# A change to a kernel

A Trainium2 kernel in Tile. Each change is traced through the code before it is run; then its result is given, and at the end why.

## The inputs

From the reference program:

~~~python
D_MODEL = 1024
BATCH = 1
SEQ = 256
DEPTH = 1
DEC_BATCH = 1
DEC_SEQ = 1024
PAST_LEN = 512
GRID_W = 64
D_MIX = D_MODEL
CHUNK = 128
N_DIR = 2
EPS = 1e-6
SSD_INNER = D_MIX // 2
SSD_HEAD_DIM = 64
SSD_HEADS = SSD_INNER // SSD_HEAD_DIM
SSD_GROUPS = 2
SSD_STATE = 128
SSD_CONV = 5
SSD_CONV_DIM = SSD_INNER + 2 * SSD_GROUPS * SSD_STATE
SGU_DIM = D_MIX // 4
SGU_HEADS = 4
SGU_HEAD_DIM = SGU_DIM // SGU_HEADS
S5_DIM = D_MIX // 4
S5_GROUP_CH = 16
S5_GROUPS = S5_DIM // S5_GROUP_CH
S5_STATE = 64
D_FF = 4 * D_MODEL
OFF_Z = 0
OFF_XBC = OFF_Z + SSD_INNER
OFF_DT = OFF_XBC + SSD_CONV_DIM
OFF_SGU = OFF_DT + N_DIR * SSD_HEADS
OFF_S5 = OFF_SGU + 2 * SGU_DIM
IN_DIM = OFF_S5 + S5_DIM
kernel_name = 'hybrid_ssd_sgu_s5_diffusion_step'
_first_inputs = setup_inputs
_narrow_inputs = setup_inputs
~~~

The reference program's inputs, by name, type and shape:

~~~text
x_prompt: float32 [1, 256, 1024]
x_sample: float32 [1, 1024, 1024]
state_ssd: float32 [1, 1, 2, 8, 64, 128]
state_s5_re: float32 [1, 1, 2, 16, 64]
state_s5_im: float32 [1, 1, 2, 16, 64]
c: float32 [1, 1024]
c_ctx: float32 [1024]
ada_w: float32 [1, 1024, 6144]
ada_b: float32 [1, 6144]
norm1_g: float32 [1, 1024]
norm2_g: float32 [1, 1024]
w_in: float32 [1, 1024, 2320]
ssd_conv_w: float32 [1, 5, 1024]
ssd_conv_b: float32 [1, 1024]
ssd_dt_bias: float32 [1, 2, 8]
ssd_a_log: float32 [1, 2, 8]
ssd_d: float32 [1, 8]
ssd_norm_g: float32 [1, 512]
sgu_norm_g: float32 [1, 256]
sgu_w: float32 [1, 4, 128, 128]
sgu_b: float32 [1, 4, 128]
s5_lambda_re: float32 [1, 2, 16, 64]
s5_lambda_im: float32 [1, 2, 16, 64]
s5_log_dt: float32 [1, 2, 16]
s5_b_re: float32 [1, 16, 64, 16]
s5_b_im: float32 [1, 16, 64, 16]
s5_c_re: float32 [1, 16, 16, 64]
s5_c_im: float32 [1, 16, 16, 64]
s5_d: float32 [1, 256]
s5_glu_w: float32 [1, 256, 256]
s5_glu_b: float32 [1, 256]
w_out: float32 [1, 1024, 1024]
ffn_w1: float32 [1, 1024, 4096]
ffn_w2: float32 [1, 4096, 1024]
final_norm_g: float32 [1024]
~~~

## The kernel

This version passes the check below. Parts that the changes do not touch are left out, as marked.

~~~python
import math
from contextlib import ExitStack, contextmanager
import numpy as np
import concourse.bass as bass
import concourse.tile as tile
from concourse import mybir
from concourse._compat import with_exitstack
F32 = mybir.dt.float32
F32R = mybir.dt.float32r
ACT = mybir.ActivationFunctionType
ALU = mybir.AluOpType
PSUM = bass.MemoryType.PSUM
DRAM = bass.MemoryType.DRAM
D = 1024
KD = 8
NCTX = 256
NLAT = 1024
NT = NCTX + NLAT
# ... lines 19 to 22 left out
XW = 1284
JP = 163
# ... lines 25 to 33 left out
def trunk_kernel(ctx: ExitStack, tc: tile.TileContext, I, O):
    nc = tc.nc
    V, S, G, T = nc.vector, nc.scalar, nc.gpsimd, nc.tensor
    def load(dst, src, eng=None):
        (eng or nc.sync).dma_start(out=dst, in_=src)
    def f32(ap):
        return ap.bitcast(F32)
    def tt(out, a, b, op, eng=V):
        eng.tensor_tensor(out=out, in0=a, in1=b, op=op)
    def stt(out, a, sc, b, op0, op1):
        V.scalar_tensor_tensor(out=out, in0=a, scalar=sc, in1=b, op0=op0, op1=op1)
    def act(out, in_, func, **kw):
        S.activation(out=out, in_=in_, func=func, **kw)
# ... lines 47 to 56 left out
    cst = ctx.enter_context(tc.tile_pool(name="cst", bufs=1))
    dram = ctx.enter_context(tc.tile_pool(name="dram", bufs=1, space=DRAM))
    big = ctx.enter_context(tc.tile_pool(name="big", bufs=1))
    wp = ctx.enter_context(tc.tile_pool(name="wp", bufs=2))
# ... lines 61 to 63 left out
    y_d = dram.tile([512, NT], F32, name="y_d")
# ... lines 65 to 73 left out
    pk1 = cst.tile([128, PK1_N], F32, name="pk1")
    load(pk1, I["pk1"])
    pk2 = cst.tile([128, PK2_N], F32, name="pk2")
    def field(name, pk3=None):
        t, tab = (pk1, PK1) if name in PK1 else (pk2, PK2) if name in PK2 else (pk3, PK3)
        o, shape = tab[name]
        n = int(np.prod(shape))
        v = t[:, o:o + n]
        if len(shape) == 2:
            v = v.rearrange("p (a b) -> p a b", a=shape[0])
        return v
    cT, adab, g1 = field("cT"), field("adab"), field("g1")
    g2, gf, ident, tri = field("g2"), field("gf"), field("ident"), field("tri")
    convw, convb, ssdg, sgug = field("convw"), field("convb"), field("ssdg"), field("sgug")
    glub, dtb, alog, dcol = field("glub"), field("dtb"), field("alog"), field("dcol")
    ones = cst.tile([128, 128], F32, name="ones")
    G.memset(ones, 1.0)
    epst = cst.tile([128, 1], F32, name="epst")
    G.memset(epst, EPS)
# ... lines 93 to 98 left out
    nega = cst.tile([128, 16], F32, name="nega")
    ps = ctx.enter_context(tc.tile_pool(name="ps", bufs=1, space=PSUM))
    psw = [None]
    @contextmanager
    def banks(name):
        with tc.tile_pool(name=name, bufs=1, space=PSUM) as psw[0]:
            yield
    psA = ExitStack()
    psA.enter_context(banks("psA"))
    def bank(tag, bufs=1):
        return (psw[0] if tag[0] == "w" else ps).tile([128, 512], F32, tag=tag, name=f"ps_{tag}", bufs=bufs)
    sc = cst.tile([128, 8, 32], F32, name="sc")
    V.memset(sc, 0.0)
    th = cst.tile([128, 8, 2], F32, name="thc")
    act(th, cT, ACT.Tanh, scale=0.5)
    stt(th, th, 1.0, cT, ALU.add, ALU.mult)
    V.tensor_scalar(out=sc[:, :, 0:2], in0=th, scalar1=0.5, scalar2=None, op0=ALU.mult)
    hi = [None] * 3
    lo = [None] * 3
    def big_tiles(t):
        n = TILES[t][1]
        hi[t] = big.tile([128, KD, n], F32R, tag=f"hi{t}", name=f"hi{t}")
        lo[t] = big.tile([128, KD, n], F32R, tag=f"lo{t}", name=f"lo{t}")
    def adaln(q, wtile, W=1024):
        n = W // 4
        J = n // 128
        pa = bank("ad")[:, 0:n]
        for k in range(8):
            w = wtile()
            load(w, I["ada_w"][k * 128:(k + 1) * 128, q * W:(q + 1) * W])
            for i in range(4):
                T.matmul(pa[32 * i:32 * i + 32, :], lhsT=sc[:, k, :],
                         rhs=w[:, i * n:(i + 1) * n], start=(k == 0), stop=(k == 7))
            if k < 7:
                yield
        rw = cst.tile([128, 256], F32, tag="adar", name="adar", bufs=1)[:, 0:n]
        S.copy(rw, pa)
        pt = bank("ad")[:, 0:n]
        for j in range(J):
            T.transpose(pt[:, j * 128:(j + 1) * 128], rw[:, j * 128:(j + 1) * 128], ident)
        cs = slice(q * 4 * J, (q + 1) * 4 * J)
        tt(mod[:, cs, :].rearrange("p (i j) s -> p i j s", i=4),
           pt.rearrange("p (j i z) -> p i j z", j=J, i=4)[:, :, :, 0:2],
           adab[:, cs].rearrange("p (i j) -> p i j", i=4).unsqueeze(3).to_broadcast([128, 4, J, 2]),
           ALU.add)
        yield
# ... lines 145 to 152 stand in the diff
        for j in range(nb):
            for i, q in enumerate(sq):
                T.matmul(p[:, j:j + 1], lhsT=q[:, j * 128:(j + 1) * 128], rhs=ones[:, 0:1],
                         start=(i == 0), stop=(i == len(sq) - 1))
        rstd(p[:, 0:nb], rt, d)
        p = bank(tag, bufs)
# ... lines 159 to 165 stand in the diff
        wh = wp.tile([128, 8, 128], F32R, tag="wh", name="wh", bufs=2)
        wl = wp.tile([128, 8, 128], F32R, tag="wl", name="wl", bufs=2)
        split(wh, wl, raw)
        return wh, wl
    def mm3(out, wh, wl, xh, xl, nk):
        for k in range(nk):
            T.matmul(out, lhsT=wh(k), rhs=xh(k), start=(k == 0), stop=False)
            T.matmul(out, lhsT=wh(k), rhs=xl(k), start=False, stop=False)
            T.matmul(out, lhsT=wl(k), rhs=xh(k), start=False, stop=(k == nk - 1))
    def proj_tile(t, w):
        p = bank("mm", 2)
        n = TILES[t][1]
        mm3(p[:, :n], lambda k: w[0][:, k, :], lambda k: w[1][:, k, :],
            lambda k: hi[t][:, k, :], lambda k: lo[t][:, k, :], KD)
        return p[:, :n]
    evp = ctx.enter_context(tc.tile_pool(name="evp", bufs=1))
    pcv = ctx.enter_context(tc.tile_pool(name="pcv", bufs=1))
    p1 = ctx.enter_context(tc.tile_pool(name="p1", bufs=1))
    def xbt(name, shape, dt=F32):
        return p1.tile(shape, dt, tag="xb", name=name, bufs=2)
    def cvt(name, shape, dt=F32):
        return pcv.tile(shape, dt, tag="cv", name=name, bufs=2)
    def ev(name, dt=F32):
        return evp.tile([128, 512], dt, tag="ev", name=name, bufs=7)
    BLK = [(t, o) for t in range(3) for o in range(0, TILES[t][1], 256)]
# ... lines 191 to 200 stand in the diff
        t, o = BLK[i]
        sq = []
        for j in range(4):
# ... lines 204 to 213 stand in the diff
            x = xb_[i][:, k]
            stt(x, x, gs1[:, k, s:s + 1], r, ALU.mult, ALU.mult)
            act(h, x, ACT.Identity, bias=mod[:, k, s:s + 1])
# ... lines 217 to 223 stand in the diff
            for _ in adaln(q, lambda: stage.pop(0)):
                pass
        stt(gs1, mod[:, 8:16, :], 1.0, g1.unsqueeze(2).to_broadcast([128, 8, 2]), ALU.add, ALU.mult)
    s5h0, s5dd = field("h0"), field("s5dd")
    s5rho = cst.tile([128, 16], F32, name="s5rho")
    s5fin = cst.tile([128, 2, 2, 8], F32, name="s5fin")
    def s5_tables(pool, tmp):
        def tl(name, shape=(128, 16)):
            return tmp.tile(list(shape), F32, name=name)
        R = {}
        c = pool.tile([128, 2, 8, 16], F32, name="s5c")
        bb = pool.tile([128, 2, 2, 8, 16], F32, name="bb")
        pwy = pool.tile([128, 2, 8, 2, 9], F32, name="pwy")
        pwx = pool.tile([128, 2, 8, 2, 8], F32, name="pwx")
        el = pool.tile([128, 2, 16, 17], F32, name="el")
        eh = pool.tile([128, 2, 16, 9], F32, name="eh")
        pk3 = tmp.tile([128, PK3_N], F32, name="pk3")
        load(pk3, I["pk3"])
        lre, lim, st = field("lamre", pk3), field("lamim", pk3), tl("step")
# ... lines 243 to 248 stand in the diff
        mag = tl("mag")
        act(mag, xr_, ACT.Exp)
        k = tl("kk")
        V.tensor_scalar(out=k, in0=xi, scalar1=1.0 / TWO_PI, scalar2=MAGIC, op0=ALU.mult, op1=ALU.add)
        V.tensor_scalar(out=k, in0=k, scalar1=-MAGIC, scalar2=None, op0=ALU.add)
        for cc in (PI_HI, PI_MID, PI_LO):
            stt(xi, k, -cc, xi, ALU.mult, ALU.add)
        PI_F = float(np.nextafter(np.float32(math.pi), np.float32(0)))
        V.tensor_scalar(out=xi, in0=xi, scalar1=-PI_F, scalar2=PI_F, op0=ALU.max, op1=ALU.min)
        xc = tl("xc_")
        V.tensor_scalar(out=xc, in0=xi, scalar1=math.pi / 2, scalar2=None, op0=ALU.is_gt)
        V.tensor_scalar(out=xc, in0=xc, scalar1=-TWO_PI, scalar2=math.pi / 2, op0=ALU.mult, op1=ALU.add)
        tt(xc, xc, xi, ALU.add)
        V.tensor_scalar(out=xc, in0=xc, scalar1=-PI_F, scalar2=PI_F, op0=ALU.max, op1=ALU.min)
        ph = tmp.tile([128, 2, 16], F32, name="ph")
        act(ph[:, 0], xc, ACT.Sin)
        act(ph[:, 1], xi, ACT.Sin)
        lb = tmp.tile([128, 2, 16], F32, name="lb")
        for i in range(2):
            tt(lb[:, i], ph[:, i], mag, ALU.mult)
        t1, t2 = tl("t1_"), tl("t2_")
        tt(t1, lre, lre, ALU.mult)
        tt(t2, lim, lim, ALU.mult)
        tt(t1, t1, t2, ALU.add)
        inv = tl("inv")
        V.reciprocal(out=inv, in_=t1)
        nr = tl("nr")
        V.tensor_scalar(out=nr, in0=lb[:, 0], scalar1=-1.0, scalar2=None, op0=ALU.add)
        cf = tmp.tile([128, 2, 16], F32, name="cf")
        tt(t1, nr, lre, ALU.mult)
        tt(t2, lb[:, 1], lim, ALU.mult)
        tt(t1, t1, t2, ALU.add)
        tt(cf[:, 0], t1, inv, ALU.mult)
        tt(t1, lb[:, 1], lre, ALU.mult)
        tt(t2, nr, lim, ALU.mult)
        tt(t1, t1, t2, ALU.subtract)
        tt(cf[:, 1], t1, inv, ALU.mult)
        ta = tmp.tile([128, 2, 8, 16], F32, name="ta_")
        tb = tmp.tile([128, 2, 8, 16], F32, name="tb_")
        for d in range(2):
            cfr = [cf[:, i, d * 8:(d + 1) * 8].unsqueeze(2).to_broadcast([128, 8, 16]) for i in range(2)]
            cmul(bb[:, 0, d], bb[:, 1, d], cfr[0], cfr[1], b[:, 0], b[:, 1], ta[:, 0], tb[:, 0], V)
        V.tensor_copy(out=c[:, 0], in_=c0[:, 0])
        V.tensor_scalar(out=c[:, 1], in0=c0[:, 1], scalar1=-1.0, scalar2=None, op0=ALU.mult)
        pw = tmp.tile([128, 2, 16, 9], F32, name="pw")
# ... lines 294 to 310 left out
        act(s5rho, xr_, ACT.Exp, scale=8.0)
# ... lines 312 to 316 left out
        for i in range(3):
            dst = el[:, :, :, 1] if i == 2 else u[1 + i]
            cmul(dst[:, 0], dst[:, 1], src[:, 0], src[:, 1], src[:, 0], src[:, 1], g1_, g2_, G)
            src = dst
        for tab, top in ((el, 16), (eh, 8)):
            G.memset(tab[:, 0, :, 0:1], 1.0)
            G.memset(tab[:, 1, :, 0:1], 0.0)
            if tab is eh:
                for i in range(2):
                    G.tensor_copy(out=eh[:, i, :, 1:2], in_=el[:, i, :, 16:17])
            m = 1
            while m < top:
                bc = [tab[:, i, :, m:m + 1].to_broadcast([128, 16, m]) for i in range(2)]
                cmul(tab[:, 0, :, m + 1:2 * m + 1], tab[:, 1, :, m + 1:2 * m + 1],
                     tab[:, 0, :, 1:m + 1], tab[:, 1, :, 1:m + 1], bc[0], bc[1],
                     gp1[:, :, 0:m], gp2[:, :, 0:m], G)
# ... lines 333 to 335 left out
    def s5_prep(pool, R, gp, pk, bds):
        E = G
# ... lines 338 to 349 left out
        for par in range(2):
            for i in range(2):
                S.copy(yz[i * 64:(i + 1) * 64, par, :],
                       Y[par * 64:(par + 1) * 64, i].rearrange("p d k c -> p (d k c)"))
        load(yc_d[gp], yz.rearrange("p a n -> p (a n)"), nc.scalar)
        AB = wp.tile([128, 8, 128], F32, tag="wraw", name="AB", bufs=2).rearrange("p a b -> p (a b)")
# ... lines 356 to 365 left out
        px = bank("w", 5)
        for d in range(2):
            for i in range(2):
                T.transpose(px[:, (d * 2 + i) * 128:(d * 2 + i + 1) * 128],
                            X[:, i, d].rearrange("p k c -> p (k c)"), ident)
        xT_ = pool.tile([128, 512], F32, tag="xT_", name="xT_", bufs=1)
        S.copy(xT_, px)
        load(xt_d[gp], xT_, nc.scalar)
        bd = bds[gp % 2]
        for par in range(2):
            G.tensor_copy(out=bd[par * 64:(par + 1) * 64, :, :, par * 16:(par + 1) * 16],
# ... lines 377 to 391 left out
        cmul(o[0], o[1], L[0], L[1], H[0], H[1], ea, eb, G)
        for i in range(2):
            G.tensor_copy(out=Et[:, i, :, 161:162], in_=dg(eh, i)[:, :, 8:9])
        S.copy(Et[:, :, :, 0:33], Et[:, :, :, 33:66])
        S.copy(Et[:, :, :, 162:196], Et[:, :, :, 33:67])
        load(et_d[gp], Et.rearrange("p a b c -> p (a b c)"), nc.scalar)
    def s5_taps(pool, pk, hf):
        kt = pool.tile([128, 240], F32, tag="kt", name="kt", bufs=1)
        S.copy(kt[:, 112:240], pk[:, 0:128])
        S.copy(kt[:, 0:112], pk[:, 128:240])
        tt(kt[:, 112:128], kt[:, 112:128], pk[:, 240:256], ALU.add)
        for tau in range(8):
            load(kt_d[hf * 8:(hf + 1) * 8, tau].rearrange("g c n -> g c n"), kt[:, (7 - tau) * 16:(7 - tau) * 16 + 128], nc.scalar)
    def s5_prep_all(pool, R):
        bds = [pool.tile([128, 2, 2, 32], F32, name=f"bd{i}") for i in range(2)]
        for z in bds:
            G.memset(z, 0.0)
        for hf in range(2):
            pk = bank("w", 5)
            for a in range(4):
                s5_prep(pool, R, hf * 4 + a, pk, bds)
                if a < 3:
                    yield
            s5_taps(pool, pk, hf)
            yield
    def s5_in_start(m):
        us = cvt("us", [128, 8, JP])
        for pad in (0, 33, 162):
            G.memset(us[:, :, pad:pad + 1], 0.0)
        return us
    def s5_in_tile(t, w, us):
        p = proj_tile(t, w)
        if t == 0:
            S.copy(us[:, :, 1:33], p.rearrange("p (j t) -> p t j", t=8))
        else:
            S.copy(us[:, :, 34:162].rearrange("p t (w j) -> p t w j", j=2)[:, :, :, t - 1],
# ... lines 428 to 431 left out
    def s5_main(pool, gp, s5zm):
# ... lines 433 to 443 left out
        for d in range(2):
# ... lines 445 to 450 left out
            if d == 0:
                e_ = [Et[:, i, 0, 0:JP] for i in range(2)]
            else:
                e_ = [Et[:, i, 1, 33:196][:, ::-1] for i in range(2)]
            eb_ = [z.unsqueeze(1).to_broadcast([128, 2, JP]) for z in e_]
# ... lines 456 to 473 left out
            hb = pool.tile([128, 2, JP], F32, tag="hb", name="hb", bufs=2)
            tt(ha, Gt, eb_[0], ALU.mult, G)
            tt(hb, Gt, eb_[1], ALU.mult, G)
            at = 32 if d == 0 else 1
            for par in range(2):
                rs = slice(par * 64, (par + 1) * 64)
                tt(Ht[0:64, par, :], ha[rs, 0], hb[rs, 1], ALU.subtract, G)
                tt(Ht[64:128, par, :], ha[rs, 1], hb[rs, 0], ALU.add, G)
                for i in range(2):
                    S.copy(s5fin[rs, i, d, gp:gp + 1], Ht[i * 64:(i + 1) * 64, par, at:at + 1])
            Hs.append(Ht)
        yield
        py = bank("w", 5)
        y2 = pool.tile([128, 2, 161], F32, tag="y2", name="y2", bufs=2)
        for par in range(2):
            o = py[:, par * 161:(par + 1) * 161]
# ... lines 490 to 497 left out
    def s5_glu():
        gw = ev("gw").rearrange("p (k m) -> p k m", k=2)
# ... lines 500 to 507 left out
        for m in range(2):
# ... lines 509 to 511 left out
            for t0, tn in ((0, 3), (3, 3), (6, 2)):
                pg = bank("mm", 2)[:, 0:tn * 161]
# ... lines 514 to 516 left out
                sg = ev("sg")[:, 0:tn * 161]
# ... lines 518 to 525 left out
    sguw = ev("sguw").rearrange("p (h q) -> p h q", h=4)
    load(sguw, I["sguwT"], nc.scalar)
    sgub = ev("sgub")[:, 0:256].rearrange("p (a q) -> p a q", a=2)
# ... lines 529 to 536 left out
            raw = wp.tile([128, 8, 128], F32, tag="wraw", name="wraw", bufs=2)
# ... lines 538 to 545 left out
    def vdt(c, wv):
        t = 0 if c < 2 else (1 if c < 6 else 2)
        o = c * 128 - TILES[t][0]
        p = bank("mm", 2)
        mm3(p[:, :272], lambda k: hi[t][:, k, o:o + 128], lambda k: lo[t][:, k, o:o + 128],
            lambda k: wv[k // 4][0][:, k % 4, :], lambda k: wv[k // 4][1][:, k % 4, :], KD)
        if c % 5 == 0:
            va.append(xbt("va", [128, 5, 256]))
        S.copy(va[c // 5][:, c % 5, :], p[:, 0:256])
        V.tensor_copy(out=dtr[:, c, :], in_=p[:, 256:272])
    def sgu_mix():
        for v in va:
            act(v, v, ACT.Gelu_apprx_tanh)
        for c in range(NCH):
            vq = ev("vq")[:, 0:256]
            act(vq, va[c // 5][:, c % 5, :], ACT.Square, accum_out=vss[:, c:c + 1])
        rstd(vss, vr, 256)
        for c in range(NCH):
            v = va[c // 5][:, c % 5, :]
            V.tensor_scalar(out=v, in0=v, scalar1=vr[:, c:c + 1], scalar2=None, op0=ALU.mult)
            pm = bank("mm", 2)
# ... lines 567 to 569 left out
            mx = ev("vq")[:, 0:256].rearrange("p (a b) -> p a b", a=2)
            for a in range(2):
                stt(mx[:, a, :], pm[:, a * 128:(a + 1) * 128], sgug[:, a:a + 1], sgub[:, a, :], ALU.mult, ALU.add)
# ... lines 573 to 577 left out
    def dt_chain():
        def small(name, shape):
            t_ = ev(name)[:, 0:160]
            return t_.rearrange("p (a b) -> p a b", a=shape[1])
        x = small("dtx", [128, NCH, 16])
        tt(x, dtr, dtb.unsqueeze(1).to_broadcast([128, NCH, 16]), ALU.add)
        e = small("dte", [128, NCH, 16])
        act(e, x, ACT.Abs)
        act(e, e, ACT.Exp, scale=-1.0)
        u1 = small("dtu", [128, NCH, 16])
        V.tensor_scalar(out=u1, in0=e, scalar1=1.0, scalar2=None, op0=ALU.add)
        ln = small("dtl", [128, NCH, 16])
        act(ln, u1, ACT.Ln)
        V.tensor_scalar(out=u1, in0=u1, scalar1=-1.0, scalar2=None, op0=ALU.add)
        iz = small("dtz", [128, NCH, 16])
        V.tensor_scalar(out=iz, in0=u1, scalar1=0.0, scalar2=None, op0=ALU.is_equal)
        tt(ln, ln, iz, ALU.add)
        tt(u1, u1, iz, ALU.add)
        V.reciprocal(out=u1, in_=u1)
# ... lines 597 to 602 left out
        for d in range(2):
            tt(dta[:, d, :].rearrange("p (c h) -> p c h", h=8), DTD[:, d, :].rearrange("p (c h) -> p c h", h=8),
               nega[:, d * 8:(d + 1) * 8].unsqueeze(1).to_broadcast([128, NCH, 8]), ALU.mult)
        pc = bank("ad")
# ... lines 607 to 609 left out
        S.copy(col[:, 0], pc[:, 0:80])
        act(col[:, 1], pc[:, 80:160], ACT.Copy, scale=-1.0)
        act(wdec.rearrange("p d c -> p (d c)"), pc[:, 160:320], ACT.Exp)
        tt(wdec[:, 1], wdec[:, 1], DTD[:, 1], ALU.mult)
        act(dtot.rearrange("p d c -> p (d c)"), pc[:, 320:480], ACT.Exp)
        pr = bank("ad")
        for d in range(2):
            T.matmul(pr[0:80, d * 128:(d + 1) * 128], lhsT=dta[:, d, :], rhs=tri[:, d, :], start=True, stop=True)
        rws = ev("rws")[:, 0:256].rearrange("p (d q) -> p d q", d=2)
        S.copy(rws[0:80, :, :].rearrange("p d q -> p (d q)"), pr[0:80, 0:256])
        load(rows_d.rearrange("d c q -> c d q"), rws[0:80, :, :])
    def u_slab(m):
        w = wslab(I["w_in"][:, 1552 + m * 128:1552 + (m + 1) * 128])
        for t, (t0, n) in enumerate(TILES):
            p = proj_tile(t, w)
            us = ev("ue")[:, :n]
            act(us, p, ACT.Gelu_apprx_tanh)
            load(u_d[m * 128:(m + 1) * 128, t0:t0 + n], us, nc.scalar)
    def z_slab(m):
        w = wslab(I["w_in"][:, m * 128:(m + 1) * 128])
        for t, (t0, n) in enumerate(TILES):
            p = proj_tile(t, w)
            zs = ev("ze")[:, :n]
            act(zs, p, ACT.Tanh, scale=0.5)
            stt(zs, zs, 1.0, p, ALU.add, ALU.mult)
            load(z_d[m * 128:(m + 1) * 128, t0:t0 + n], zs)
    def xbc_slab(m):
        w = wslab(I["w_in"][:, 512 + m * 128:512 + (m + 1) * 128])
        xr = cvt("xr", [128, XW + 4])
        G.memset(xr[:, 0:2], 0.0)
        G.memset(xr[:, 258:262], 0.0)
        G.memset(xr[:, 1286:1288], 0.0)
        for t, (t0, n) in enumerate(TILES):
            p = proj_tile(t, w)
            o = 2 + t0 + (4 if t else 0)
            S.copy(xr[:, o:o + n], p)
        acc = xbt("xbc", [128, XW])
        act(acc, xr[:, 0:XW], ACT.Identity, scale=cwh[:, m, 0:1], bias=cbh[:, m:m + 1])
        for j in range(1, 5):
            stt(acc, xr[:, j:j + XW], cwh[:, m, j:j + 1], acc, ALU.mult, ALU.add)
        th = xr[:, 0:XW]
        act(th, acc, ACT.Tanh)
        act(th, th, ACT.Identity, bias=ones[:, 0:1])
        tt(acc, th, acc, ALU.mult, G)
        g, a = (m // 2, m % 2) if m < 4 else (m % 2, m // 2)
        load(xbc_d[g, a], acc)
    def ssd_group(pool, g):
# ... lines 657 to 663 stand in the diff
            return t[:, d, c * 8 + g * 4:c * 8 + g * 4 + 4]
        def tok_major(xc):
            pt = bank("wa", 2)
            for a in range(3):
                T.transpose(pt[:, a * 128:(a + 1) * 128], xc[:, a], ident)
            bt = pool.tile([128, 128], F32, tag="bt", name="bt", bufs=2)
            S.copy(bt, pt[:, 256:384])
            return pt[:, 0:256].rearrange("p (h e) -> p h e", h=4), bt, pt[:, 384:512]
        def new_state(tag, bufs, d, c, px, bt, h, name):
            xw = pool.tile([128, 4, 64], F32, tag="xw", name="xw", bufs=2)
            tt(xw, px, scal(wdec, d, c).unsqueeze(2).to_broadcast([128, 4, 64]), ALU.mult, V if d else G)
            pst = bank("ws")[:, 0:256]
            T.matmul(pst, lhsT=bt, rhs=xw.rearrange("p h e -> p (h e)"), start=True, stop=True)
            hn = pool.tile([128, 256], F32, tag=tag, name=name, bufs=bufs)
            if h is None:
                S.copy(hn, pst)
            else:
                v4 = lambda z: z.rearrange("p (h e) -> p h e", h=4)
                tt(v4(hn), v4(h), scal(dtot, d, c).unsqueeze(2).to_broadcast([128, 4, 64]), ALU.mult, G)
                tt(hn, hn, pst, ALU.add)
            return hn
        def init(d, tag, bufs):
            h = pool.tile([128, 256], F32, tag=tag, name="h0", bufs=bufs)
            load(h, I["ssd0"][:, d * 512 + g * 256:d * 512 + (g + 1) * 256])
            return h
        def right():
            px, bt, _ = tok_major(chunk_xbc(1, 3))
# ... lines 691 to 697 stand in the diff
            for c in range(9, 2, -1):
                px, bt, _ = tok_major(chunk_xbc(c, 3))
                hb[c - 1] = new_state(f"hb{g}", 9, 1, c, px, bt, hb[c], "hb")
                yield
        def outputs():
            hf = None
            for c in range(NCH):
                if c == 2:
                    load(O["ssdo"][:, g * 256:(g + 1) * 256], hf)
                    hf = init(0, "hf", 2)
                xc = chunk_xbc(c, 4)
# ... lines 709 to 715 stand in the diff
                for hh in range(4):
                    act(rb[:, 1, hh], rb[:, 1, hh], ACT.Identity, bias=cbk[:, hh:hh + 1])
                    stt(rb[:, 1, hh], rb[:, 0, hh], cf[:, hh:hh + 1], rb[:, 1, hh], ALU.subtract, ALU.min)
                act(rb[:, 1], rb[:, 1], ACT.Exp)
                px, bt, pcb = tok_major(xc)
                T.matmul(pcb, lhsT=xc[:, 2], rhs=xc[:, 3], start=True, stop=True)
                cm = pool.tile([128, 2, 128], F32, tag="cm", name="cm", bufs=2)
                tt(cm, pcb.unsqueeze(1).to_broadcast([128, 2, 128]), tri[:, 0:2], ALU.mult)
                for d, E in ((0, V), (1, G)):
                    tt(rb[:, d], rb[:, 1], cm[:, d].unsqueeze(1).to_broadcast([128, 4, 128]), ALU.mult, E)
                xd = pool.tile([128, 2, 4, 64], F32, tag="xd", name="xd", bufs=2)
                tt(xd, px.unsqueeze(1).to_broadcast([128, 2, 4, 64]),
                   DTD[:, :, c * 8 + g * 4:c * 8 + g * 4 + 4].unsqueeze(3).to_broadcast([128, 2, 4, 64]), ALU.mult)
                py = bank("wb", 2)[:, 0:256].rearrange("p (a q) -> p a q", a=2)
                for a in range(2):
                    T.matmul(py[:, a, :], lhsT=diagd[:, 2 * g + a, :], rhs=xc[:, a], start=True, stop=False)
                    for d in range(2):
                        for par in range(2):
                            T.matmul(py[par * 64:(par + 1) * 64, a, :], lhsT=xd[:, d, 2 * a + par],
                                     rhs=rb[:, d, 2 * a + par], start=False, stop=(d == 1))
                hs_ = (hf, hb[c])
                dirs = [d for d in range(2) if hs_[d] is not None]
                po = bank("wb", 2).rearrange("p (d a q) -> p d a q", d=2, a=2)
                for d in dirs:
                    for a in range(2):
# ... lines 741 to 751 stand in the diff
        return right(), outputs()
    gate1, sh2, gate2 = mod[:, 16:24, :], mod[:, 24:32, :], mod[:, 40:48, :]
    def mixed_tile(t):
        t0, n = TILES[t]
        big_tiles(t)
        sq = ev("sq")[:, :n]
        yg = []
        for k in range(4):
            y, z = ev("y")[:, :n], ev("z")[:, :n]
            load(y, y_d[k * 128:(k + 1) * 128, t0:t0 + n])
            load(z, z_d[k * 128:(k + 1) * 128, t0:t0 + n])
            stt(y, z, 0.5, y, ALU.mult, ALU.mult)
            act(z if k else sq, y, ACT.Square)
            if k:
                tt(sq, sq, z, ALU.add, G)
            yg.append(y)
        for k in range(2):
            u, mx = ev("u")[:, :n], ev("mx")[:, :n]
            load(u, u_d[k * 128:(k + 1) * 128, t0:t0 + n])
            load(mx, mix_d[k * 128:(k + 1) * 128, t0:t0 + n])
            tt(u, u, mx, ALU.mult)
            split(hi[t][:, 4 + k, :], lo[t][:, 4 + k, :], u)
        for k in range(2):
            m5 = ev("m5")[:, :n]
            load(m5, m5_d[k * 128:(k + 1) * 128, t0:t0 + n])
# ... lines 777 to 783 stand in the diff
    def acc_tile(m):
        a = (cvt if m < 2 else xbt if m < 4 else p2t)("acc", [128, NT])
        load(a, I["xT"][m * 128:(m + 1) * 128, :], nc.sync)
        return a
    def out_slab(m, tiles):
        w = wslab(I["w_out"][:, m * 128:(m + 1) * 128])
        for t in tiles:
            p = proj_tile(t, w)
            t0, n = TILES[t]
            a = acc[m][:, t0:t0 + n]
            s = STREAM[t]
            stt(a, p, gate1[:, m, s:s + 1], a, ALU.mult, ALU.add)
    with tc.tile_pool(name="pv", bufs=1) as pv, tc.tile_pool(name="p5", bufs=1) as p5, ExitStack() as stk:
        px = stk.enter_context(tc.tile_pool(name="px", bufs=1))
        x_block(0, px)
        with tc.tile_pool(name="p5t", bufs=1) as p5t:
            R5 = s5_tables(p5, p5t)
        p5w = stk.enter_context(tc.tile_pool(name="p5w", bufs=1))
        r = x_stats(0)
        wv = [v_weights(pv, 0)]
        ada_norm1()
        wv.append(v_weights(pv, 1))
        x_norm(0, r)
        x_block(1, px)
        x_block(2, px)
        w5 = [wslab(I["w_in"][:, 2064 + m * 128:2192 + m * 128], nc.scalar) for m in range(2)]
        us = [s5_in_start(m) for m in range(2)]
        x_block(3, px)
# ... lines 812 to 821 stand in the diff
            if i % 2 == 0:
                for m in range(2):
                    s5_in_tile(i // 2, w5[m], us[m])
        for m in range(2):
            s5_in_store(m, us[m])
# ... lines 827 to 834 stand in the diff
        V.memset(s5zm, 1.0)
        for pad in (0, 33, 162):
            V.memset(s5zm[:, :, pad:pad + 1], 0.0)
        prev = None
        for gp in range(8):
            cur = s5_main(p5m, gp, s5zm)
            next(cur)
            if prev:
                next(prev, None)
            prev = cur
        next(prev, None)
    load(O["s5o"].rearrange("r p d g -> p r d g"), s5fin)
    for m in (0, 1, 4, 6):
        xbc_slab(m)
    dt_chain()
    for m in range(2):
        u_slab(m)
    psA.close()
    with tc.tile_pool(name="pd", bufs=1) as pd, banks("psB"):
        diagd = pd.tile([128, 4, 128], F32, name="diagd")
        for i in range(4):
            G.tensor_scalar(out=diagd[:, i], in0=ident, scalar1=dcol[:, i:i + 1], scalar2=None, op0=ALU.mult)
        (right0, out0), (right1, out1) = [ssd_group(pd, g) for g in range(2)]
        ada = (x for q in range(4, 12) for x in adaln(q, lambda: pd.tile([128, 512], F32, tag="aw", name="aw", bufs=2), 512))
        def step(n):
            for _ in range(n):
                next(ada, None)
        def drain(g):
            for _ in g:
                pass
        drain(right0)
# ... lines 866 to 876 stand in the diff
        s5_glu()
        acc = []
        ow = iter(())
        for c, _ in enumerate(out1):
# ... lines 881 to 888 stand in the diff
            out_slab(m, (0, 1))
    p2 = ctx.enter_context(tc.tile_pool(name="p2", bufs=1))
    ctx.enter_context(banks("psC"))
    def p2t(name, shape):
# ... lines 893 to 907 stand in the diff
        big_tiles(t)
        for k in range(KD):
            tm = ev("tm")[:, :n]
            stt(tm, acc[k][:, t0:t0 + n], gs2[:, k, s:s + 1], r, ALU.mult, ALU.mult)
            act(hi[t][:, k, :], tm, ACT.Identity, bias=sh2[:, k, s:s + 1])
            stt(lo[t][:, k, :], tm, sh2[:, k, s:s + 1], f32(hi[t][:, k, :]), ALU.add, ALU.subtract)
    acc += [acc_tile(m) for m in range(4, KD)]
    mixed_tile(2)
    for m in range(4, 8):
        out_slab(m, (0, 1))
    for t in (0, 1):
        norm2_apply(t, norm2_stats(t))
    for m in range(8):
        out_slab(m, (2,))
    def ffn1_start(i):
        w = wslab(I["w1"][:, i * 128:(i + 1) * 128])
        hh = p2.tile([128, NT], F32R, tag="hh", name="hh", bufs=2)
        hl = p2.tile([128, NT], F32R, tag="hl", name="hl", bufs=2)
        return w, hh, hl
    def ffn1(h, tiles):
        w, hh, hl = h
        for t in tiles:
            t0, n = TILES[t]
            p = proj_tile(t, w)
            r = ev("rl")[:, :n]
            act(r, p, ACT.Relu)
            act(r, r, ACT.Square)
            split(hh[:, t0:t0 + n], hl[:, t0:t0 + n], r)
    def w2_rows(i):
        raw = wp.tile([128, 8, 128], F32, tag="wraw", name="wraw", bufs=2).rearrange("p a b -> p (a b)")
        load(raw, I["w2"][i * 128:(i + 1) * 128, :])
        wh = p2.tile([128, D], F32R, tag="w2h", name="w2h", bufs=2)
        wl = p2.tile([128, D], F32R, tag="w2l", name="w2l", bufs=2)
        split(wh, wl, raw)
        return wh, wl
    def ffn2(hw, m, t0, n):
        p = bank("w", 5)[:, :n]
        sl = slice(m * 128, (m + 1) * 128)
        for j, (h, w) in enumerate(hw):
            xh, xl = h[1][:, t0:t0 + n], h[2][:, t0:t0 + n]
            T.matmul(p, lhsT=w[0][:, sl], rhs=xh, start=(j == 0), stop=False)
            T.matmul(p, lhsT=w[0][:, sl], rhs=xl, start=False, stop=False)
            T.matmul(p, lhsT=w[1][:, sl], rhs=xh, start=False, stop=(j == len(hw) - 1))
        a = acc[m][:, t0:t0 + n]
        s = int(t0 >= NCTX)
        stt(a, p, gate2[:, m, s:s + 1], a, ALU.mult, ALU.add)
    def final_norm(t0):
        tags = [("hi0", "lo0"), ("hi1", "hi1"), ("lo1", "lo1"), ("hi2", "hi2"), ("lo2", "lo2")][t0 // 256]
        last = t0 == NT - 256
        if t0:
            z = big.tile([128, 2, KD, 256], F32, tag=tags[0], name="fin")
            sq, o = z[:, 0], z[:, 1]
        else:
            sq, o = [big.tile([128, KD, 256], F32, tag=g_, name="fin") for g_ in tags]
        for k in range(KD):
            act(sq[:, k], acc[k][:, t0:t0 + 256], ACT.Square)
            if last and k:
                tt(sq[:, 0], sq[:, 0], sq[:, k], ALU.add)
# ... lines 966 to 972 stand in the diff
                act(o[:, k], x, ACT.Copy, scale=gk)
                tt(o[:, k], o[:, k], r, ALU.mult, G)
            else:
                stt(o[:, k], x, gk, r, ALU.mult, ALU.mult)
            if k % 2:
                load(O["yT"][(k - 1) * 128:(k + 1) * 128, t0:t0 + 256].rearrange("(a p) n -> p a n", p=128), o[:, k - 1:k + 1])
    NF = DFF // 128
    hs = [ffn1_start(i) for i in range(2)]
    r = norm2_stats(2)
    ffn1(hs[0], (0, 1))
    norm2_apply(2, r)
    ffn1(hs[1], (0, 1))
    for h in hs:
        ffn1(h, (2,))
    for i in range(NF - 2):
        w = w2_rows(i)
        for m in range(8):
            for t0, n in TILES:
                ffn2([(hs[0], w)], m, t0, n)
        hs = [hs[1], ffn1_start(i + 2)]
        ffn1(hs[1], (0, 1, 2))
    hw = [(hs[j], w2_rows(NF - 2 + j)) for j in range(2)]
    for t0 in range(0, NT, 256):
        for m in range(8):
            ffn2(hw, m, t0, 256)
        if t0:
            final_norm(t0 - 256)
    final_norm(NT - 256)
_OUT = {"yT": (D, NT), "ssdo": (128, 1024), "s5o": (2, 128, 2, 8)}
def _pack(fields):
    tab, o = {}, 0
    for n, shape in fields:
# ... lines 1005 to 1014 stand in the diff
    def col(v, n):
        return v.reshape(n, 128).T
    def sg(v):
        return v.reshape(2, 8, 2, 64).transpose(2, 3, 0, 1).reshape(128, 16)
    def sb(v):
        return v.reshape(8, 2, 64, 16).transpose(1, 2, 0, 3).reshape(128, 8, 16)
    k, q = np.arange(128)[:, None], np.arange(128)[None, :]
    tri = np.stack([k <= q, k >= q, k > q, k < q], axis=1).astype(np.float32)
    def rows(v):
        return np.broadcast_to(v.reshape(1, -1), (128, v.size))
    P = dict(
        cT=np.stack([f["c_ctx"], f["c"][0]], axis=-1).reshape(8, 128, 2).transpose(1, 0, 2),
        adab=col(f["ada_b"][0], 48), g1=col(f["norm1_g"][0], 8), g2=col(f["norm2_g"][0], 8),
        gf=col(f["final_norm_g"], 8),
        convw=f["ssd_conv_w"][0].T.reshape(8, 128, 5).transpose(1, 0, 2), convb=col(f["ssd_conv_b"][0], 8),
        dtb=rows(f["ssd_dt_bias"][0]), alog=rows(f["ssd_a_log"][0]),
        dcol=np.repeat(f["ssd_d"][0].reshape(4, 2).T, 64, axis=0), ssdg=col(f["ssd_norm_g"][0], 4),
        sgug=col(f["sgu_norm_g"][0], 2), glub=col(f["s5_glu_b"][0], 2),
        lamre=sg(f["s5_lambda_re"][0]), lamim=sg(f["s5_lambda_im"][0]),
        logdt=np.repeat(f["s5_log_dt"][0].reshape(2, 8, 2).transpose(2, 0, 1).reshape(2, 16), 64, axis=0),
        h0=np.stack([sg(f["state_s5_re"][0, 0]), sg(f["state_s5_im"][0, 0])], axis=1),
        b5=np.stack([sb(f["s5_b_re"][0]), sb(f["s5_b_im"][0])], axis=1),
        c5=np.stack([sb(f["s5_c_re"][0].transpose(0, 2, 1)), sb(f["s5_c_im"][0].transpose(0, 2, 1))], axis=1),
        s5dd=np.tile(f["s5_d"][0].reshape(16, 16).T, (8, 1)),
        ident=np.eye(128, dtype=np.float32), tri=tri,
    )
    def pack(tab):
        return np.concatenate([np.ascontiguousarray(P[n]).reshape(128, -1) for n in tab], axis=1)
    A = dict(
        xT=np.concatenate([f["x_prompt"][0], f["x_sample"][0]], axis=0).T,
        pk1=pack(PK1), pk2=pack(PK2), pk3=pack(PK3),
        ada_w=f["ada_w"][0], w_in=f["w_in"][0], w_out=f["w_out"][0], w1=f["ffn_w1"][0], w2=f["ffn_w2"][0],
        sguwT=f["sgu_w"][0].transpose(2, 0, 1), sgub=f["sgu_b"][0], gluw=f["s5_glu_w"][0],
        ssd0=f["state_ssd"][0, 0].transpose(3, 0, 1, 2).reshape(128, 1024),
    )
    return {n: np.ascontiguousarray(v) for n, v in A.items()}
def unlayout(r):
    yT = np.asarray(r["yT"]).T
    ssd = np.asarray(r["ssdo"]).reshape(128, 2, 8, 64).transpose(1, 2, 3, 0)
    s5 = np.asarray(r["s5o"]).reshape(2, 2, 64, 2, 8).transpose(0, 3, 4, 1, 2).reshape(2, 2, 16, 64)
    return (np.ascontiguousarray(yT[None, :NCTX]), np.ascontiguousarray(yT[None, NCTX:]),
            np.ascontiguousarray(ssd[None, None]), np.ascontiguousarray(s5[0][None, None]),
            np.ascontiguousarray(s5[1][None, None]))
def kernel(**inputs):
    import concourse.bacc as _bacc
# ... lines 1060 to 1063 left out
    I = {n: nc.dram_tensor(n, a.shape, mybir.dt.from_np(a.dtype), kind="ExternalInput").ap() for n, a in arrays.items()}
# ... lines 1065 to 1069 left out
~~~

## The check

Each version is built for the chip and then run in the instruction-level simulator with its race detector on. The run must end, and the outputs must be finite and agree with the reference within bounds. A version can fail by a data race, a semaphore race, a deadlock, NaN or inf, wrong values, a read of memory that it has not written, or a refusal by the build. The simulator fills memory that was never written with NaN and refuses most reads of bytes that still belong to an earlier tile. Tile gives a tile its slot at its first write; tiles of one tag take their slots in the order in which the code first writes them, while other ready work may be reordered; a deadlock over slots is found when the kernel is built.

## Change 1, to the kernel above

~~~diff
--- before.py
+++ after.py
@@ -145,8 +145,7 @@
     def rstd(pss_ap, r_ap, n):
         act(r_ap, pss_ap, ACT.Sqrt, scale=1.0 / n, bias=epst)
         V.reciprocal(out=r_ap, in_=r_ap)
-    def rows_rstd(sq, r, d, tag="ad", bufs=1):
-        n = r.shape[-1]
+    def rows_rstd(sq, n, d, tag="ad", bufs=1):
         nb = n // 128
         rt = cst.tile([128, 4], F32, tag="rt", name="rt", bufs=3)[:, 0:nb]
         p = bank(tag, bufs)
@@ -159,7 +158,7 @@
         for j in range(nb):
             T.matmul(p[:, j * 128:(j + 1) * 128], lhsT=rt[:, j:j + 1].to_broadcast([128, 128]), rhs=ident,
                      start=True, stop=True)
-        S.copy(r, p[:, 0:n])
+        return p[:, 0:n]
     def wslab(src, eng=None):
         raw = wp.tile([128, 8, 128], F32, tag="wraw", name="wraw", bufs=2)
         load(raw, src.rearrange("(k p) m -> p k m", p=128), eng)
@@ -191,10 +190,11 @@
     xb_ = []
     def x_block(i, px):
         t, o = BLK[i]
-        if o == 0:
-            big_tiles(t)
+        if i == 2:
+            x = big.tile([128, KD, 256], F32, tag="hi2", name="x2")
+        else:
+            x = px.tile([128, KD, 256], F32, tag="x", name="x", bufs=2)
         c0 = TILES[t][0] + o
-        x = px.tile([128, KD, 256], F32, tag="x", name="x", bufs=2)
         load(x, I["xT"].rearrange("(k p) n -> p k n", p=128)[:, :, c0:c0 + 256])
         xb_.append(x)
     def x_stats(i):
@@ -204,10 +204,12 @@
             sq.append(ev("sq").rearrange("p (a n) -> p a n", a=2))
             act(sq[j], xb_[i][:, 2 * j:2 * j + 2], ACT.Square)
         r = ev("r")[:, 0:256]
-        rows_rstd([q[:, a] for q in sq for a in range(2)], r, D)
+        S.copy(r, rows_rstd([q[:, a] for q in sq for a in range(2)], 256, D))
         return r
     def x_norm(i, r):
         t, o = BLK[i]
+        if o == 0:
+            big_tiles(t)
         s = STREAM[t]
         for k in range(KD):
             h, l = hi[t][:, k, o:o + 256], lo[t][:, k, o:o + 256]
@@ -217,7 +219,7 @@
             stt(l, x, mod[:, k, s:s + 1], f32(h), ALU.add, ALU.subtract)
     def ada_norm1():
         stage = []
-        for tag in ("hi1", "lo1", "hi2", "lo2"):
+        for tag in ("hi2", "lo2", "hi1", "lo1"):
             st_ = big.tile([128, 4, 1024], F32, tag=tag, name="adaw")
             stage += [st_[:, i, :] for i in range(4)]
         for q in (1, 0):
@@ -243,6 +245,8 @@
         b = field("b5", pk3).rearrange("p r (g c) -> p r g c", g=8)
         c0 = field("c5", pk3).rearrange("p r (g c) -> p r g c", g=8)
         act(st, field("logdt", pk3), ACT.Exp)
+        act(nega, alog, ACT.Exp)
+        V.tensor_scalar(out=nega, in0=nega, scalar1=-1.0, scalar2=None, op0=ALU.mult)
         xr_, xi = tl("xr_"), tl("xi_")
         tt(xr_, lre, st, ALU.mult)
         tt(xi, lim, st, ALU.mult)
@@ -657,7 +661,7 @@
         hb = {1: None}
         def chunk_xbc(c, n):
             o = xoff(c)
-            xc = pool.tile([128, n, 128], F32, tag=f"xc{n}", name="xc", bufs=2)
+            xc = pool.tile([128, 4, 128], F32, tag="xc", name="xc", bufs=3)[:, 0:n]
             load(xc, xbc_d[g, 0:n, :, o:o + 128].rearrange("a p n -> p a n"))
             return xc
         def scal(t, d, c):
@@ -691,7 +695,7 @@
             hb[0] = new_state(f"hb{g}", 9, 1, 1, px, bt, None, "hb")
             yield
             px, bt, _ = tok_major(chunk_xbc(0, 3))
-            hbf = new_state("hbf", 1, 1, 0, px, bt, hb[0], "hbf")
+            hbf = new_state("hf", 2, 1, 0, px, bt, hb[0], "hbf")
             load(O["ssdo"][:, 512 + g * 256:512 + (g + 1) * 256], hbf)
             hb[9] = init(1, f"hb{g}", 9)
             yield
@@ -709,7 +713,7 @@
                 rb = pool.tile([128, 2, 4, 128], F32, tag="rb", name="rb", bufs=3)
                 load(rb, rows_d[:, c * 8 + g * 4:c * 8 + g * 4 + 4, :].partition_broadcast(128))
                 cf, cbk = scal(col, 0, c), scal(col, 1, c)
-                er = pool.tile([128, 2, 2, 128], F32, tag="er", name="er", bufs=2)
+                er = pool.tile([128, 2, 2, 128], F32, tag="er", name="er", bufs=3)
                 for par in range(2):
                     rs = slice(par * 64, (par + 1) * 64)
                     act(er[rs], rb[rs].rearrange("p d (a e) q -> p d a e q", e=2)[:, :, :, par], ACT.Exp)
@@ -741,11 +745,10 @@
                         T.matmul(po[:, d, a], lhsT=hs_[d][:, a * 128:(a + 1) * 128], rhs=xc[:, 3], start=True, stop=True)
                 ds = slice(dirs[0], dirs[-1] + 1)
                 tt(er[:, ds], po[:, ds], er[:, ds], ALU.mult)
-                e_ = er[:, dirs[0]]
-                tt(e_, e_, py, ALU.add)
+                tt(cm, er[:, dirs[0]], py, ALU.add)
                 if len(dirs) == 2:
-                    tt(e_, e_, er[:, 1], ALU.add, G)
-                load(y_d[g * 256:(g + 1) * 256].rearrange("(a p) n -> p a n", p=128)[:, :, c * 128:(c + 1) * 128], e_)
+                    tt(cm, cm, er[:, 1], ALU.add, G)
+                load(y_d[g * 256:(g + 1) * 256].rearrange("(a p) n -> p a n", p=128)[:, :, c * 128:(c + 1) * 128], cm)
                 if c < NCH - 1:
                     hf = new_state("hf", 2, 0, c, xd[:, 0], bt, hf, "hf")
                 yield
@@ -777,7 +780,7 @@
             act(hi[t][:, 6 + k, :], m5, ACT.Copy, scale=0.5)
             stt(lo[t][:, 6 + k, :], m5, 0.5, f32(hi[t][:, 6 + k, :]), ALU.mult, ALU.subtract)
         r = ev("r")[:, :n]
-        rows_rstd([sq], r, 512, *(("mm", 2) if t < 2 else ("ad", 1)))
+        S.copy(r, rows_rstd([sq], n, 512, *(("mm", 2) if t < 2 else ("ad", 1))))
         for k in range(4):
             stt(yg[k], yg[k], ssdg[:, k:k + 1], r, ALU.mult, ALU.mult)
             split(hi[t][:, k, :], lo[t][:, k, :], yg[k])
@@ -812,10 +815,12 @@
         x_block(4, px)
         load(pk2, I["pk2"])
         prep = s5_prep_all(p5w, R5)
+        rs = {i: x_stats(i) for i in (1, 2)}
         for i in range(1, 5):
-            x_norm(i, x_stats(i))
+            x_norm(i, rs[i])
             next(prep)
-            next(prep)
+            if i < 3:
+                rs[i + 2] = x_stats(i + 2)
         for i in range(5):
             for c in (2 * i, 2 * i + 1):
                 vdt(c, wv)
@@ -827,8 +832,8 @@
         V.tensor_scalar(out=cwh, in0=convw, scalar1=0.5, scalar2=None, op0=ALU.mult)
         V.tensor_scalar(out=cbh, in0=convb, scalar1=0.5, scalar2=None, op0=ALU.mult)
         V.tensor_scalar(out=glubh, in0=glub, scalar1=0.5, scalar2=None, op0=ALU.mult)
-        act(nega, alog, ACT.Exp)
-        V.tensor_scalar(out=nega, in0=nega, scalar1=-1.0, scalar2=None, op0=ALU.mult)
+        for _ in prep:
+            pass
         sgu_mix()
     with tc.tile_pool(name="p5m", bufs=1) as p5m:
         s5zm = p5m.tile([128, 2, JP], F32, name="s5zm")
@@ -866,11 +871,10 @@
         for m in (2, 3, 5, 7):
             xbc_slab(m)
         for c, _ in enumerate(out0):
-            step(6)
+            step(3)
             if c >= 5:
                 next(right1, None)
                 next(right1, None)
-        step(4)
         drain(right1)
         z_slab(0)
         z_slab(1)
@@ -881,8 +885,10 @@
             if c == 0:
                 z_slab(2)
                 z_slab(3)
+            step(4)
             if c in (2, 6):
                 mixed_tile(c // 4)
+        step(64)
         stt(gs2, mod[:, 32:40, :], 1.0, g2.unsqueeze(2).to_broadcast([128, 8, 2]), ALU.add, ALU.mult)
         acc = [acc_tile(m) for m in range(4)]
         for m in range(4):
@@ -893,15 +899,15 @@
         return p2.tile(shape, F32, tag="acc", name=name, bufs=4)
     def norm2_stats(t):
         t0, n = TILES[t]
-        tot = ev("sq")[:, :n]
-        act(tot, acc[0][:, t0:t0 + n], ACT.Square)
-        for k in range(1, KD):
-            sq = ev("sq")[:, :n]
+        ring = [p2.tile([128, 2, 512], F32, tag="w2l", name="sq", bufs=2)[:, i, :n] for i in (0, 1)]
+        ring += [p2.tile([128, 2, 512], F32, tag="w2l", name="sq", bufs=2)[:, i, :n] for i in (0, 1)]
+        tot = ring[0]
+        for k in range(KD):
+            sq = ring[1 + k % 3] if k else tot
             act(sq, acc[k][:, t0:t0 + n], ACT.Square)
-            tt(tot, tot, sq, ALU.add, G)
-        r = ev("r")[:, :n]
-        rows_rstd([tot], r, D)
-        return r
+            if k:
+                tt(tot, tot, sq, ALU.add, G)
+        return rows_rstd([tot], n, D)
     def norm2_apply(t, r):
         t0, n = TILES[t]
         s = STREAM[t]
@@ -966,7 +972,7 @@
             elif k % 2:
                 tt(sq[:, k - 1], sq[:, k - 1], sq[:, k], ALU.add, G)
         r = ev("r")[:, 0:256]
-        rows_rstd([sq[:, k] for k in ((0,) if last else range(0, KD, 2))], r, D)
+        S.copy(r, rows_rstd([sq[:, k] for k in ((0,) if last else range(0, KD, 2))], 256, D))
         for k in range(KD):
             x, gk = acc[k][:, t0:t0 + 256], gf[:, k:k + 1]
             if k in (2, 5, 7):
@@ -1005,10 +1011,10 @@
         tab[n] = (o, shape)
         o += int(np.prod(shape))
     return tab, o
-PK1, PK1_N = _pack([("cT", (8, 2)), ("adab", (48,)), ("g1", (8,)), ("h0", (2, 16)), ("ident", (128,))])
+PK1, PK1_N = _pack([("cT", (8, 2)), ("adab", (48,)), ("g1", (8,)), ("h0", (2, 16)), ("alog", (16,)), ("ident", (128,))])
 PK3, PK3_N = _pack([("lamre", (16,)), ("lamim", (16,)), ("logdt", (16,)), ("b5", (2, 128)), ("c5", (2, 128))])
 PK2, PK2_N = _pack([("g2", (8,)), ("gf", (8,)), ("tri", (4, 128)), ("convw", (8, 5)), ("convb", (8,)),
-                    ("ssdg", (4,)), ("sgug", (2,)), ("glub", (2,)), ("dtb", (16,)), ("alog", (16,)),
+                    ("ssdg", (4,)), ("sgug", (2,)), ("glub", (2,)), ("dtb", (16,)),
                     ("dcol", (4,)), ("s5dd", (16,))])
 def layout(inp):
     f = {k: np.asarray(v) for k, v in inp.items()}
~~~

### Trace

1. The hunks, in order.
- `rows_rstd` takes `n` and returns the PSUM view `p[:, 0:n]` (tag `ad` or `mm`), without copying it.
- `x_block`: block 2 goes to `big` tag `hi2` (8 KiB); `big_tiles` leaves.
- `x_stats` copies the result to `ev("r")`; `x_norm` calls `big_tiles`.
- `ada_norm1`: staging order `hi2, lo2, hi1, lo1`.
- `nega` is computed in `s5_tables`.
- `xc3`/`xc4` become one tag `xc`, bufs 3; `hbf` joins tag `hf`, bufs 2; `er` gets bufs 3.
- The y sum is written into `cm`.
- `mixed_tile` copies into `r`.
- `x_stats` runs two blocks ahead; `prep` gets 4 steps and is drained before `sgu_mix`.
- `ada` steps: 3 per trip of `out0`, 4 per trip of `out1`, then `step(64)`.
- `norm2_stats`: squares in `p2` tag `w2l`, bufs 2; returns a PSUM view.
- `final_norm` copies into `r`.
- `alog` moves from `PK2` to `PK1`.

2. Tag `hi2`, one slot. `vdt` maps chunks 0-1, 2-5, 6-9 to tiles 0, 1, 2, so `BLK` is (0,0), (1,0), (1,256), (2,0), (2,256). First writes in code order: `adaw`, then `x2`, then `hi[2]` in `x_norm(3)`. Is `x2` still needed when `hi[2]` wants the slot? Its last read is in `x_norm(2)`, which writes `hi[1]`, `lo[1]` and reads `rs[2]`; none of that waits on `hi[2]`. Tag `x` (2 slots) holds x0, x1, x3, x4: x3 waits for `x_norm(0)`, x4 for `x_norm(1)`. Neither needs x4 or `pk2`, so no cycle forms. The stage list still supplies 16 views for 2 × 8 loads.

3. `alog`. `field` picks `pk1` because the name is now in `PK1`; `load(pk1, I["pk1"])` precedes `s5_tables`, and `pack(PK1)` walks the same table. `nega` is first read in `dt_chain`, after both writes.

4. Tag `ev`, 7 slots. `sguw` and `sgub` are loaded early and live until `sgu_mix`. In `x_stats` the loop over `j` reads every square again for `j = 1`, so four squares are live together. During `x_stats(2)`: 2 + `rs[1]` + 4 = 7, exactly full. `rs[2]` is written by `S.copy` after the matmuls have read the squares, so their slots are back. `x_norm(1)` frees `rs[1]`; `x_stats(3)` holds 2 + `rs[2]` + 4 = 7, and `x_stats(4)` likewise with `rs[3]`. The printed users fit. Lines 529 to 536 and most of `s5_prep` are left out.

5. `prep` yields 8 times. Four `next` calls finish `hf = 0` with its taps; the drain does `hf = 1` inside the same `with`, before `s5_main` reads the tables. The tags used in the omitted part of `s5_prep` cannot be checked against the two live `va` tiles.

6. SSD tags. `tok_major` reads `xc[:, 0..2]`, and slab 3 is read only in `outputs`, where `chunk_xbc(c, 4)` loads it. Space per partition: `xc` 7168 → 6144 B, `hbf` −1024 B, `er` +2048 B, net 0. Does `hbf` starve `hf`? `right0` is drained before `out0` begins. In `right1`, `hbf` is written after trip c = 5 of `out0`: the state from c = 5 holds one slot, and the one from c = 4 has been read, so `hbf` takes the other. Its store to `ssdo` frees it for c = 6.

7. `cm`. Shapes agree: `cm`, `er[:, dirs[0]]` and `py` are all [128, 2, 128]. The VectorE add has one PSUM input, and the GpSimd add touches only `cm` and `er`, both SBUF. The mask in `cm` is last read by `tt(rb[:, d], rb[:, 1], cm[:, d]...)`, and `py` itself depends on those `rb` results, so the overwrite follows them by data flow.

8. `ada`. Eight values of q with 8 yields each give 64 steps. `out0` spends 30, leaving q = 7 open in bank `ad` (one slot). Does anything else take `ad` meanwhile? `z_slab`, the printed `s5_glu` lines and `mixed_tile(0)`, `mixed_tile(1)` use `mm`; SSD uses `wa`, `wb`, `ws`. The other 34 steps end in trip c = 8 of `out1`. `gs2` reads `mod[:, 32:40]` (q = 8, 9) and `out_slab` reads `gate1` after `step(64)`, so all columns are written.

9. `norm2_stats`, the ring. In `[p2.tile([128, 2, 512], F32, tag="w2l", name="sq", bufs=2)[:, i, :n] for i in (0, 1)]` the call `p2.tile` stands inside the comprehension and runs once per `i`. The two lines therefore create four tiles, not two tiles with two halves each. Name them A = `ring[0]`, B, C, D = `ring[3]`. The tag has two slots of 4096 B. The index `1 + k % 3` gives:
- k = 0: A (`tot`), takes slot 0.
- k = 1: `ring[2]` = C, takes slot 1.
- k = 2: `ring[3]` = D, needs a slot.
- k = 3: B; k = 4: C; k = 5: D; k = 6: B; k = 7: C.

Can a slot come free for D at k = 2? A is released after the matmuls of `rows_rstd([tot], n, D)`, which read the final `tot`. C is released after its last read, `tt(tot, tot, sq, ALU.add, G)` at k = 7. That add reads `tot` as left by k = 6, back through the add at k = 2, which reads D. So D's first write waits for a release of A or C, and both releases wait for D's contents. Reordering does not help: A must stay for the whole chain, and B, C, D have overlapping lives, so four slots are needed against two. The cycle arises in the first call, `norm2_stats(0)`, on every schedule.

10. The PSUM `r`. In `norm2_apply`, `stt(tm, acc[k]..., gs2..., r, ...)` runs on VectorE with one PSUM input, which the Trainium skill's page "PSUM — Partial Sum Buffer" allows. `norm2_stats(2)` keeps `ad` across `ffn1(hs[0], (0, 1))`, which uses `mm` only. `x_stats`, `mixed_tile` and `final_norm` copy to SBUF first, so the GpSimd multiply in `final_norm` never sees PSUM.

11. Weighing. Steps 2 to 8 and 10 close on the printed lines; the exactly full `ev` tag and the late half of `prep` depend partly on omitted lines, and trouble there would also be a wait for slots. Step 9 is certain: four live tiles on a two-slot tag. The forecast is that the scheduler finds this slot deadlock while the kernel is built, so the simulator never runs.

Verdict before the run: it deadlocks (chance of passing: 3 in 100).

### Result

The version deadlocked.

~~~text
DeadlockException: Deadlock detected!
Tile sq_6398 (needed by I-6402, InstActivation from kernel.py::46) is waiting for a slot of tag 'w2l' of pool 'p2' (bufs=2); all of that tag's slots are held by sq_6395, sq_6397.
Tile wraw_7265 (needed by I-7266, InstDMACopy from kernel.py::38) is waiting for a slot of tag 'wraw' (without tag= or offset=, a tile's tag is its name) of pool 'wp' (bufs=2); all of that tag's slots are held by wraw_7041, wraw_7167.
Tile wh_7169 (needed by I-7171, InstActivation from kernel.py::46) is waiting for a slot of tag 'wh' (without tag= or offset=, a tile's tag is its name) of pool 'wp' (bufs=2); all of that tag's slots are held by wh_6781, wh_6789.
If the tiles on a line above must be live at the same time, raise bufs= for their tag or give some of them another tag.
  line 1072, in kernel: with _tile.TileContext(nc, schedule_with_timeline_sim=True) as tc:
~~~

## Trying a fix

Step 9 found it: sq_6398 is D, sq_6395 and sq_6397 are A and C, on w2l's bufs=2; the wraw and wh lines are likely downstream. A repair needs four live views in two tiles, without more space. No other printed comprehension repeats the slip.

~~~diff
--- before.py
+++ after.py
@@ -900,6 +900,6 @@
     def norm2_stats(t):
         t0, n = TILES[t]
-        ring = [p2.tile([128, 2, 512], F32, tag="w2l", name="sq", bufs=2)[:, i, :n] for i in (0, 1)]
-        ring += [p2.tile([128, 2, 512], F32, tag="w2l", name="sq", bufs=2)[:, i, :n] for i in (0, 1)]
+        pair = [p2.tile([128, 2, 512], F32, tag="w2l", name="sq", bufs=2) for _ in range(2)]
+        ring = [z[:, i, :n] for z in pair for i in (0, 1)]
         tot = ring[0]
         for k in range(KD):
~~~

Two tiles of 4096 B now fill the two slots, and their four halves serve all eight squares. Each call frees the first tile after its matmuls and the second after the add at k = 7, in each case before the next call or `w2_rows` takes its slot. Space is unchanged. The new risk is reuse of a half, which the tracked reads and writes order. A deadlock had kept the simulator from testing the other hunks, chiefly the PSUM `r` and the `cm` sum; steps 7 and 10 make trouble there unlikely. Chance of passing: 90 in 100.

The patched version passed the check.

The run confirms that two tiles with two halves each end the slot deadlock and that outputs, races and the other hunks together pass; no hunk was tested alone, and the patched version was not run on a chip. The patch cures the fault for the check. It gives up nothing of the change: the three rotating squares, the PSUM `r` and the space stay. Raising `bufs` on `w2l` to four would instead need 8192 B more.

## Why change 1 failed

The rule comes from the code and the message: a tag with `bufs=2` has two slots, and a tile holds its slot from its first write to its last access. A view made by slicing does not create a tile, but each `p2.tile(...)` call does. In the starting kernel `tot` was one `ev("sq")` tile held until `rows_rstd`, and the other seven squares were fresh `ev("sq")` tiles, each released after one add.

On a chip. The build stops while the instructions are being ordered, so no program exists and nothing reaches a chip.

The trace in hindsight. Step 9 decided it: it counted the tiles that the comprehension creates and took their first writes in the order of the loop index. Steps 4 and 5 rested on left-out lines (the users of `ev` and the body of `s5_prep`). The patched version keeps the early `x_stats` calls and the late drain of `prep`, so both doubts close for the build and the simulator. It also keeps the PSUM `r` of step 10 and the shared `hi2` and `hf` tags of steps 2 and 6. The trace named no second fault, and the run showed none.

To carry over. When a change builds a ring of views with a comprehension, check whether `pool.tile(...)` stands inside it and count the tiles really created. Compare the number that are live together, including an accumulator and any tile the loop index returns to, with the tag's `bufs`.
